# A change to a kernel

A Trainium2 kernel in Tile. Each change is traced through the code before it is run; then its result is given, and at the end why.

## The inputs

From the reference program:

~~~python
D_MODEL = 1024
BATCH = 1
SEQ = 512
DEPTH = 2
GRID_W = 64
CTX_LEN = 256
N_EVEN = (DEPTH + 1) // 2
N_ODD = DEPTH // 2
HEAD_DIM = 64
ATTN_HEADS = (D_MODEL // 2) // HEAD_DIM
ATTN_KV_HEADS = ATTN_HEADS // 4
ATTN_GROUP = ATTN_HEADS // ATTN_KV_HEADS
WINDOW = 128
ATTN_BLOCK = 128
ROPE_BASE = 10000.0
HGRN_EXPAND = 128
HGRN_WIDTH = D_MODEL // 2
HGRN_HEADS = HGRN_WIDTH // HGRN_EXPAND
HGRN_DK = HGRN_EXPAND
HGRN_DV = HGRN_EXPAND
CHUNK = 64
RET_HEADS = 4
RET_DK = D_MODEL // RET_HEADS
RET_DV = 2 * RET_DK
RET_BASE = 10000.0
FFN_HIDDEN = -(-8 * D_MODEL // (3 * 256)) * 256
A_Q = ATTN_HEADS * HEAD_DIM
A_KV = ATTN_KV_HEADS * HEAD_DIM
EVEN_PARTS = (('a_q', A_Q), ('a_k', A_KV), ('a_v', A_KV), ('b_q', HGRN_WIDTH), ('b_ff', HGRN_WIDTH),
              ('b_fb', HGRN_WIDTH), ('b_i', HGRN_WIDTH), ('b_g', HGRN_WIDTH))
EVEN_IN = A_Q + 2 * A_KV + 5 * HGRN_WIDTH
EVEN_OUT = A_Q + HGRN_HEADS * HGRN_DV
ODD_OUT = RET_HEADS * RET_DV
EPS = 1e-6
def setup_inputs(seed=0):
    out = dict(first_inputs(seed))
    for name, value in second_inputs(seed + 1).items():
        if name != "x":
            out[name + "_2"] = value
    return out
def setup_inputs(seed=0):
    import zlib
    import numpy as np
    out = dict(_drawn_inputs(seed))
    spreads = {}
    factors = {'norm_g': 3.002,
     'attn_qk_norm_g': 8.0,
     'attn_sink': 8.0,
     'hgrn_out_norm_g': 8.0,
     'hgrn_lb': 8.0,
     'conv_dw_b_2': 11.458,
     'conv_ln_b_2': 20.404,
     'diff_lambda_k2_2': 11.322,
     'post_mix_w_2': 4.056,
     'pre_mlp_w_2': 3.759,
     'post_mlp_w_2': 4.194,
     'conv_ln_w_2': 7.074,
     'diff_lambda_k1_2': 3.797,
     'diff_subln_w_2': 5.852,
     'delta_norm_w_2': 8.0}
    for name, (base, spread) in spreads.items():
        noise = np.random.default_rng([zlib.crc32(name.encode()), seed]).standard_normal(out[name].shape)
        drawn = base * np.exp(spread * noise) if base else spread * noise
        out[name] = jnp.asarray(drawn.astype(out[name].dtype))
    for name, factor in factors.items():
        out[name] = (out[name] * factor).astype(out[name].dtype)
    return out
~~~

## The kernel

This version passes the check below. Parts that the changes do not touch are left out, as marked.

~~~python
import math
from contextlib import ExitStack
import numpy as np
import concourse.bass as bass
import concourse.tile as tile
from concourse import mybir
F32 = mybir.dt.float32
F32R = mybir.dt.float32r
U32 = mybir.dt.uint32
I32 = mybir.dt.int32
AF = mybir.ActivationFunctionType
ALU = mybir.AluOpType
AX = mybir.AxisListType
PSUM = bass.MemoryType.PSUM
P = 128
D = 1024
KT = 8
SEQ = 512
CTX = 256
FFN = 2816
def shape_constants():
# ... lines 22 to 25 left out
    same = ch[:, None] == ch[None, :]
# ... lines 27 to 47 left out
    for v, w in enumerate((64, 32, 16)):
        blk = (i // w)[:, None] == (i // w)[None, :]
        if v < 2:
            hs, ht = (s % w) >= w // 2, (t % w) >= w // 2
# ... lines 52 to 57 left out
    tok = np.arange(SEQ)
# ... lines 59 to 86 left out
    dc[:, 0] = i[:, None] % 64 <= n64
    dc[:, 1] = i[:, None] % 64 >= n64
# ... lines 89 to 95 stand in the diff
    c["rrope"] = np.stack([np.cos(ang), np.sin(ang)], 1)
    lg = np.log(1.0 - 2.0 ** (-5.0 - np.arange(4)))
# ... lines 98 to 107 left out
class Kern:
    def __init__(self, tc, I, out, tap=None):
        self.tc, self.nc, self.I, self.out = tc, tc.nc, I, out
        self._tap = tap
        self.load = {"act": 0.0, "dve": 0.0, "pool": 0.0}
        self.np = 0
        self.pd = self.px = None
    def tap(self, name, ap):
        if self._tap is not None and name in self._tap:
# ... lines 117 to 121 left out
    def split(self, hi, lo, src, n, psum=False):
# ... lines 123 to 145 left out
    def sub(self, out, a, b, n, psum=False):
        self.tt(out, a, b, n, ALU.subtract, psum)
    def tt(self, out, a, b, n, op, psum=False):
        nc = self.nc
        e = self.pick(dve=70 + 1.04 * n) if psum else self.pick(dve=70 + 1.04 * n, pool=110 + 2.2 * n)
        (nc.vector if e == "dve" else nc.gpsimd).tensor_tensor(out=out, in0=a, in1=b, op=op)
# ... lines 152 to 169 left out
    def wsplit(self, src):
        _, a, b = src.shape
        hi = self.p_whl.tile([P, 1024], F32R, tag="wh", name="wh")
        lo = self.p_whl.tile([P, 1024], F32R, tag="wl", name="wl")
# ... lines 174 to 187 left out
    def dense_tok(self, w, cols, srcs, evac, kt=KT, banks=None):
        n = sum(c[1] for c in cols)
        kk = min(kt, 1024 // n)
        kr = min(kt, 2048 // n // kk * kk)
        subs = []
        for k0 in range(0, kt, kr):
            raw = self.wload(w, cols, k0 * P, min(kr, kt - k0))
            for a in range(0, raw.shape[1], kk):
                b = min(kk, raw.shape[1] - a)
                subs.append((k0 + a, b, self.wsplit(raw[:, a:a + b])))
        if banks:
            sh, sl, _ = srcs[0]
            pss = [b() for b in banks]
            for k0, b, (wh, wl) in subs:
                for t, ps in enumerate(pss):
                    for j in range(b):
                        k = k0 + j
                        self.mm3(ps[:, :n], sh[:, k, t * P:(t + 1) * P], sl[:, k, t * P:(t + 1) * P],
                                 wh[:, j], wl[:, j], k == 0, k == kt - 1)
            for t, ps in enumerate(pss):
                evac(t, ps[:, :n])
            return
        tt = 0
        for sh, sl, m in srcs:
            for t in range(m // P):
                ps = self.psum()
                for k0, b, (wh, wl) in subs:
                    for j in range(b):
                        k = k0 + j
                        self.mm3(ps[:, :n], sh[:, k, t * P:(t + 1) * P], sl[:, k, t * P:(t + 1) * P],
                                 wh[:, j], wl[:, j], k == 0, k == kt - 1)
                evac(tt, ps[:, :n])
                tt += 1
    def banks(self, es, dense, other=0):
        self.np += 1
        self.pd = es.enter_context(self.tc.tile_pool(name=f"pd{self.np}", bufs=dense, space=PSUM))
        self.px = es.enter_context(self.tc.tile_pool(name=f"px{self.np}", bufs=other, space=PSUM)) if other else None
    def psum(self, shape=None):
# ... lines 226 to 234 left out
        mm(ps, ah, bh, start=first, stop=False)
        mm(ps, ah, bl, start=False, stop=False)
        mm(ps, al, bh, start=False, stop=last)
# ... lines 238 to 253 left out
        ps = self.psx()
# ... lines 255 to 257 left out
        nc, I = self.nc, self.I
# ... lines 259 to 283 left out
        sg = pool.tile([P, 16], F32, tag="csg", name="csg")
# ... lines 285 to 299 left out
        ps = self.psum()
# ... lines 301 to 344 left out
        tt, ts = self.nc.vector.tensor_tensor, self.nc.vector.tensor_scalar
# ... lines 346 to 354 left out
    def rstd_bcast(self, pool, tiles, n, nfeat, eps, bufs=2, gtag=None, ps=None):
        nc = self.nc
        nt = n // P
        accs = []
        for i, xk in enumerate(tiles):
            if gtag:
                sq = pool.tile([P, n], F32, tag=gtag[0], name="sq", bufs=gtag[1])
            else:
                sq = pool.tile([P, n], F32, tag=f"sa{i}" if i < 2 else "sq", name="sq", bufs=1 if i < 2 else bufs)
            nc.scalar.activation(sq, xk, AF.Square)
            if i < 2:
                accs.append(sq)
            else:
                a = accs[i % 2]
                (nc.vector, nc.gpsimd)[i % 2].tensor_tensor(out=a, in0=a, in1=sq, op=ALU.add)
        alloc = ps or self.psx
        pss = alloc()
        bmm = self.bank()
        for t in range(nt):
            for i, a in enumerate(accs):
                bmm(pss[:, t:t + 1], a[:, t * P:(t + 1) * P], self.ones[:, 0:1],
                                 start=(i == 0), stop=(i == len(accs) - 1))
        v = pool.tile([P, nt], F32, tag="nv", name="nv", bufs=2)
        nc.vector.tensor_scalar(out=v, in0=pss[:, :nt], scalar1=1.0 / nfeat, scalar2=eps, op0=ALU.mult, op1=ALU.add)
        y = pool.tile([P, nt], F32, tag="ny", name="ny", bufs=2)
        self.newton_rsqrt(pool, y, v, [P, nt], "nt")
        dg = pool.tile([P, nt, P], F32, tag=gtag[0] if gtag else "ndg", name="ndg", bufs=gtag[1] if gtag else 1)
        ps = alloc()
        for t in range(nt):
            nc.vector.tensor_scalar(out=dg[:, t], in0=self.ident, scalar1=y[:, t:t + 1], scalar2=None, op0=ALU.mult)
            nc.tensor.matmul(ps[:, t * P:(t + 1) * P], self.ones, dg[:, t], start=True, stop=True)
        return ps[:, :n]
    def norm_mod(self, pool, x, n, gs, sh, hh, hl, eps=1e-6):
        nc = self.nc
        rs = self.rstd_bcast(pool, [x[:, k, :n] for k in range(KT)], n, D, eps)
# ... lines 390 to 401 left out
        nc, I = self.nc, self.I
# ... lines 403 to 430 left out
        nc, I = self.nc, self.I
        w = I["even_w_in"][0]
        st = {}
# ... lines 434 to 439 left out
            sg = pool.tile([P, 512], F32, tag="sg", name="sg", bufs=1)
# ... lines 441 to 556 left out
        nc, I = self.nc, self.I
# ... lines 558 to 574 left out
                t = pool.tile([P, 512], F32, tag="qkv", name="qkv", bufs=2)
# ... lines 576 to 582 left out
        qk = pool.tile([P, 6, 10, 64], F32, tag="qk", name="qk")
# ... lines 584 to 590 left out
        for tt in range(6):
# ... lines 592 to 605 left out
        for tt in (4, 5, 0, 1, 2, 3):
# ... lines 607 to 612 left out
                    b = pool.tile([P, 4, 64], F32, tag="rb", name="rb", bufs=2)[:, :nh]
# ... lines 614 to 642 left out
        Pt = pool.tile([P, 4, 640], F32, tag="P", name="P", bufs=1)
# ... lines 644 to 687 left out
        tk = slice(qt * P, qt * P + P)
# ... lines 689 to 697 left out
    def swiglu(self, l, pool, srcs, targets, chunk=4):
        nc, I = self.nc, self.I
# ... lines 700 to 702 left out
        off = [0, srcs[0][2]]
        def first(j0):
# ... lines 705 to 707 left out
            for jj in range(nt):
                sgs = {}
                def ev(j, i, ps, jj=jj, sgs=sgs):
                    n = ps.shape[1]
                    if j == 0:
                        sg = pool.tile([P, 512], F32, tag=f"fs{i}", name="fs", bufs=2)
# ... lines 714 to 717 left out
                    sg = sgs[i]
# ... lines 719 to 724 left out
        def second(j0, H):
            nt = min(chunk, ntile - j0)
            hs = [(H[0][:, :, off[i]:off[i] + s[2]], H[1][:, :, off[i]:off[i] + s[2]], s[2]) for i, s in enumerate(srcs)]
            self.out_proj(wo, P * j0, nt, hs, lambda ct, i, ps: self.add_gated(targets[i][0], targets[i][1], ct, ps, ps.shape[1]))
        H = first(0)
        for j0 in range(0, ntile, chunk):
            nxt = first(j0 + chunk) if j0 + chunk < ntile else None
            second(j0, H)
            H = nxt
# ... lines 734 to 795 left out
    def ret_out(self, h, pool, A, v, g):
# ... lines 797 to 799 left out
        ps = []
# ... lines 801 to 806 left out
        rs = self.rstd_bcast(pool, ps, 512, 512, 1e-6, gtag=("t", 5))
        oh = pool.tile([P, 4, 512], F32R, tag="Ah", name="oh")
        ol = pool.tile([P, 4, 512], F32R, tag="Al", name="ol")
        for d in range(4):
            gd = g[d // 2][:, d % 2]
# ... lines 812 to 816 left out
    def layer1(self):
        tc, nc, I, x, ctx = self.tc, self.nc, self.I, self.x, self.ctx
        with ExitStack() as st:
# ... lines 820 to 823 left out
            with tc.tile_pool(name="n2", bufs=1, side="right") as p_n:
# ... lines 825 to 832 left out
            qk = self.ret_qk(0, p, a, b)
            v = self.ret_v(0, p, a, b)
            gate = self.mpart(1, 0, 2)
            for h in range(4):
# ... lines 837 to 839 left out
                if h < 3:
                    v = self.ret_v(h + 1, p, a, b)
                    qk = self.ret_qk(h + 1, p, a, b)
# ... lines 843 to 845 left out
        with ExitStack() as st:
            self.banks(st, 8)
            p_h = st.enter_context(tc.tile_pool(name="h3", bufs=1, side="right"))
            hh = p_h.tile([P, KT, 512], F32R, tag="hh", name="hh")
            hl = p_h.tile([P, KT, 512], F32R, tag="hl", name="hl")
            p_f = st.enter_context(tc.tile_pool(name="ff1", bufs=1))
# ... lines 852 to 859 left out
    def gates(self, l, pool, hsrc):
        nc, I = self.nc, self.I
# ... lines 862 to 864 left out
        hh, hl, _ = hsrc
# ... lines 866 to 872 stand in the diff
            nc.tensor.transpose(pt[:, 24 * tt:24 * tt + 24], gf[:, tt * P:(tt + 1) * P], self.ident[:24, :24])
        pt3 = pt[:, :96].rearrange("p (a b) -> p a b", a=4)
        T = lambda n: pool.tile([P, 4, 12], F32, tag=n, name=n)
        beta, a, e, u, g = T("beta"), T("ga"), T("ge_"), T("gu"), T("gg")
        nc.scalar.activation(beta, pt3[:, :, 0:12], AF.Sigmoid)
# ... lines 878 to 880 left out
        bc = lambda t: t.unsqueeze(1).to_broadcast([P, 4, 12])
# ... lines 882 to 901 left out
        gc, egc, etl, beg = T("gc"), T("egc"), T("etl"), T("beg")
        for d in range(2):
            sl = slice(6 * d, 6 * d + 6)
# ... lines 905 to 908 left out
        nc.vector.tensor_tensor(out=beg, in0=beta, in1=egc, op=ALU.mult)
        gl = pool.tile([P, 3, 2, 4, 2], F32, tag="gl", name="gl")
# ... lines 911 to 917 stand in the diff
                    o = 16 * f + 8 * d + 2 * tt
                    mm(pg[:, o:o + 2], gb[:, tt], self.dm[:, 4, 0:2], start=True, stop=True)
        nc.scalar.activation(gl.rearrange("p f a b c -> p (f a b c)"), pg[:, :48], AF.Exp)
# ... lines 921 to 931 stand in the diff
                nc.vector.scalar_tensor_tensor(out=c[:, :511], in0=ps[:, 1:], scalar=w(2), in1=c[:, :511], op0=ALU.mult, op1=ALU.add)
                nc.scalar.activation(c, c, AF.Silu)
                self.load["dve"] += 1200
                self.load["act"] += 1000
                pt = self.psf([P, 4, P])
                for tt in range(4):
                    nc.tensor.transpose(pt[:, tt], c[:, tt * P:(tt + 1) * P], self.ident)
                self.evac(tok[z].rearrange("p a b c -> p a (b c)"), pt, 512)
            return g
        for z in range(3):
            self.dense_fm(self.I["w_in_2"][l], [(1664 + 384 * z + P * f, P)], [hsrc], ev(z))
        return tok
    def delta_prep(self, l, f, pool, tok, G):
        nc = self.nc
        mm = nc.tensor.matmul
# ... lines 947 to 953 stand in the diff
        y = pool.tile([P, 2, 4, 2], F32, tag="dy", name="dy")
# ... lines 955 to 957 left out
        b64 = lambda t: t.rearrange("p a b -> p (a b)").unsqueeze(2).to_broadcast([P, 8, 64])
        kq = pool.tile([P, 4, 2, P], F32, tag="kq", name="kq", bufs=2)
        for z, t in ((0, tk), (1, tq)):
# ... lines 961 to 964 left out
            self.evac(kq[:, :, z], pt, 512)
        hs = lambda d: slice(6 * d + 2 * f, 6 * d + 2 * f + 2)
# ... lines 967 to 973 stand in the diff
            pr = self.psx([P, 4, 2, 64])
            mm(pr, self.dm[:, 5], gd, start=True, stop=True)
            nc.vector.tensor_tensor(out=gd, in0=pr, in1=gb("gc", d), op=ALU.subtract)
            e = new("e0") if d == 0 else gd
            nc.vector.tensor_scalar(out=e, in0=gd, scalar1=0.0, scalar2=None, op0=ALU.min)
            nc.scalar.activation(e, e, AF.Exp)
            self.mul(flat(e), flat(e), self.dmc[:, d].unsqueeze(1).to_broadcast([P, 8, 64]), 512)
            E["q", d] = e
            if d == 0:
                E["k", 0] = e
                nc.vector.tensor_scalar(out=gd, in0=gd, scalar1=0.0, scalar2=None, op0=ALU.max)
                nc.scalar.activation(gd, gd, AF.Exp, scale=-1.0)
                self.mul(gd, gd, gb("beta", 0), 512)
                E["l"] = gd
            else:
                eb = new("eb")
                self.tt(eb, gb("beta", 1), eye, 512, ALU.mult)
                pr = self.psx([P, 4, 2, 64])
# ... lines 992 to 1000 stand in the diff
            for tt in range(4):
                for c in range(2):
                    cr = slice(64 * c, 64 * c + 64)
                    mm(pk[cr, :, tt], kq[r, tt, 0, cr], kq[r, tt, :, cr], start=True, stop=True)
            ev = lambda o, z, e: nc.vector.tensor_tensor(out=o[:, h], in0=pk[:, z], in1=e[:, :, h], op=ALU.mult)
            ev(L1, 0, E["l"])
            ev(KK[1], 0, E["k", 1])
            ev(KK[0], 0, E["k", 0])
# ... lines 1009 to 1037 stand in the diff
            nc.vector.tensor_tensor(out=t, in0=g[:, j + 1:, j:j + 1].to_broadcast([64, n, m]),
                                    in1=X[:, j:j + 1, :m].to_broadcast([64, n, m]), op=ALU.mult)
            nc.vector.tensor_tensor(out=X[:, j + 1:, :m], in0=X[:, j + 1:, :m], in1=t, op=ALU.subtract)
        self.load["dve"] += 25000
        nc.scalar.copy(g, X.rearrange("p a b -> p b a"))
# ... lines 1043 to 1064 stand in the diff
                s0 = 64 * c + 32 * d
                c0 = 64 * c + 32 * (1 - d)
                s_, c_ = slice(s0, s0 + 32), slice(c0, c0 + 32)
                sf, cf = slice(32 * d, 32 * d + 32), slice(32 * (1 - d), 32 * (1 - d) + 32)
                pq = self.psx([P, 2, 4, 32])
                for h in range(2):
                    for tt in range(4):
                        mm(pq[c_, h, tt], KK[s_, h, tt, cf], T[s_, 4 * h + tt], start=True, stop=True)
                if d == 0:
                    nc.vector.tensor_tensor(out=Q[c_], in0=pq[c_], in1=G["beta"][c_, :, hs].rearrange("p t h -> p h t").unsqueeze(3)
                                            .to_broadcast([32, 2, 4, 32]), op=ALU.mult)
                else:
                    nc.vector.tensor_copy(Q[c_], pq[c_])
                pz = self.psx([P, 2, 4, 32])
                for h in range(2):
                    for tt in range(4):
                        mm(pz[s_, h, tt], Q[c_, h, tt], Z[c_, 4 * h + tt, cf], start=True, stop=True)
                nc.vector.tensor_scalar(out=Z[s_, :, cf], in0=pz[s_].rearrange("p h t a -> p (h t) a"), scalar1=-1.0,
                                        scalar2=None, op0=ALU.mult)
            U = pool.tile([P, 4, 2, 64], F32, tag=f"U{d}", name="U")
# ... lines 1085 to 1103 left out
    def delta_scan(self, l, f, pool, psa, st, G):
        nc = self.nc
        mm = nc.tensor.matmul
        OI = [pool.tile([P, 4, 2, 2, 64], F32, tag=f"OI{d}", name="OI") for d in range(2)]
        kq = st["kq"]
        f2 = lambda t: t.rearrange("p a b -> p (a b)")
        for n in range(8):
            pas, vns = [None, None], [None, None]
            for d in range(2):
                ch = n if d == 0 else 7 - n
                tt, c = ch // 2, ch % 2
                cr = slice(64 * c, 64 * c + 64)
                U, kd, Aq, wT = st["U"][d], st["kd"][d], st["Aq"][d], st["wT"][d]
                S, Sn = self.S[d][n % 2], self.S[d][(n + 1) % 2]
                pa = psa.tile([P, 512], F32, tag="sA", name="sA")
                if n:
                    mm(pa[cr, 0:128], wT[:, tt, cr], S, start=True, stop=True)
                    mm(pa[cr, 256:384], kq[:, tt, 1, cr], S, start=True, stop=True)
                    vn = pool.tile([P, 2, 64], F32, tag=f"vn{d}", name="vn", bufs=2)
                    nc.vector.tensor_tensor(out=f2(vn[cr]), in0=f2(U[cr, tt]), in1=pa[cr, 0:128], op=ALU.subtract)
                    vn = vn[cr]
                else:
                    vn = U[cr, tt]
                    nc.gpsimd.memset(OI[d][cr, tt, 0], 0.0)
                if n < 7:
                    mm(pa[:, 128:256], f2(kd[cr, tt]), f2(vn), start=True, stop=True)
                for h in range(2):
                    mm(pa[cr, 384 + 64 * h:448 + 64 * h], Aq[cr, h, tt], vn[:, h], start=True, stop=True)
                if n < 7:
                    for h in range(2):
                        hr = slice(64 * h, 64 * h + 64)
                        pk = pa[hr, 128 + 64 * h:192 + 64 * h]
                        if n:
                            nc.vector.scalar_tensor_tensor(out=Sn[hr, hr], in0=S[hr, hr], scalar=G["gl"][hr, f, d, tt, c:c + 1],
                                                           in1=pk, op0=ALU.mult, op1=ALU.add)
                        else:
                            nc.vector.tensor_copy(Sn[hr, hr], pk)
                if n:
                    nc.scalar.copy(OI[d][cr, tt].rearrange("p a b c -> p (a b c)"), pa[cr, 256:512])
                else:
                    nc.scalar.copy(f2(OI[d][cr, tt, 1]), pa[cr, 384:512])
        self.load["dve"] += 8000
        self.load["act"] += 6000
        return OI
    def delta_out(self, l, f, pool, OI, zd, cat, G):
        nc = self.nc
        z = pool.tile([P, 4, 2, 64], F32, tag="o2", name="zt", bufs=3)
        nc.sync.dma_start(z.rearrange("p t a b -> p t (a b)"), zd[:, :, 128 * f:128 * f + 128])
        q = [OI[d][:, :, 0] for d in range(2)]
        for d in range(2):
            b = G["egc"][:, :, 6 * d + 2 * f:6 * d + 2 * f + 2].unsqueeze(3).to_broadcast([P, 4, 2, 64])
            self.tt(q[d], q[d], b, 512, ALU.mult)
            self.tt(q[d], q[d], OI[d][:, :, 1], 512, ALU.add)
        o = pool.tile([P, 4, 2, 64], F32, tag="o2", name="oo", bufs=3)
        self.tt(o, q[0], q[1], 512, ALU.add)
        self.head_norm(pool, o, self.dnw[:, l], 1e-6, 1.0, ("o2", 3))
        self.mul(o, o, z, 512)
        self.to_feature(pool, o, cat, ("o2", 3), self.psx)
    def head_norm(self, pool, o, wrow, eps, mult, tag):
        nc = self.nc
        sq = pool.tile([P, 4, 2, 64], F32, tag=tag[0], name="hsq", bufs=tag[1])
# ... lines 1165 to 1167 left out
        nc.scalar.activation(sq, o, AF.Square)
        nc.vector.tensor_reduce(out=ss, in_=f(sq), axis=AX.X, op=ALU.add)
# ... lines 1170 to 1173 left out
        self.mul(f(o), f(o), y.unsqueeze(2).to_broadcast([P, 8, 64]), 512)
        self.mul(f(o), f(o), wrow.unsqueeze(1).to_broadcast([P, 8, 64]), 512)
    def to_feature(self, pool, o, dst, tag, ps):
        pt = ps([P, 4, P])
        for tt in range(4):
# ... lines 1179 to 1182 left out
    def conv_proj(self, l, pool, hsrc, hd):
        nc = self.nc
# ... lines 1185 to 1191 stand in the diff
                nc.vector.tensor_tensor(out=keep[0], in0=ps, in1=keep[0], op=ALU.mult)
                nc.sync.dma_start(hd[:, keep["z"]], keep[0])
# ... lines 1194 to 1196 left out
    def conv_taps(self, l, pool, hd):
        nc = self.nc
        hp = pool.tile([P, 2, 544], F32, tag="hp", name="hp")
        nc.gpsimd.memset(hp[:, :, 0:15], 0.0)
        nc.gpsimd.memset(hp[:, :, 527:544], 0.0)
        nc.sync.dma_start(hp[:, :, 15:527], hd)
        acc = pool.tile([P, 2, 512], F32, tag="cacc", name="cacc")
        for z in range(2):
            w = lambda t: self.dw[:, l, t, z:z + 1]
            a = acc[:, z]
            bias = self.vec("conv_dw_b_2", 2 * l + z, 1)
            nc.scalar.activation(a, hp[:, z, 0:512], AF.Identity, bias=bias, scale=w(0))
            for t in range(1, 31):
                v = hp[:, z, t:t + 512]
# ... lines 1211 to 1217 stand in the diff
        self.load["dve"] += 31 * 600
        self.load["pool"] += 31 * 1200
        return acc
    def conv_norm(self, l, pool, acc, cat):
        nc = self.nc
        pm = self.psum()
        bmm = self.bank()
        for t in range(4):
            for z in range(2):
# ... lines 1227 to 1240 stand in the diff
            nc.scalar.activation(a, a, AF.Silu, bias=self.vec("conv_ln_b_2", 2 * l + z, 1))
            nc.sync.dma_start(cat[:, z], a)
    def diff_proj(self, l, pool, hsrc, qk):
        nc = self.nc
# ... lines 1245 to 1252 stand in the diff
                    self.load["act"] += 480
                    self.load["dve"] += 662
                    for g in range(4):
                        x = lo if (g % 2, g // 2)[z] else hi
                        nc.sync.dma_start(qk[f][z, g], x)
                self.dense_fm(self.I["w_in_2"][l], [(c0 + P * f, P)], [hsrc], ev)
# ... lines 1259 to 1270 stand in the diff
                for z in range(2):
                    r = 64 * h + 32 * m
                    nc.sync.dma_start(t[:, 512 * z:512 * z + 512].bitcast(F32), qk[f][z, :, r:r + 32])
                s["qk"].append(t)
            if h == 0:
                s["dv"] = pool.tile([P, 4, 2, 64], F32, tag="dv", name="dv", bufs=2)
                nc.sync.dma_start(s["dv"].rearrange("p t a b -> p t (a b)"), vd[:, :, 128 * f:128 * f + 128])
                s["o"] = pool.tile([P, 4, 2, 64], F32, tag="do", name="do", bufs=2)
            else:
                s["dv"], s["o"] = heads[hd - 1]["dv"], heads[hd - 1]["o"]
            s["sm"] = pool.tile([P, 4, 2], F32, tag="dsm", name="dsm", bufs=2)
            s["rs"] = pool.tile([P, 4, 2], F32, tag="drs", name="drs", bufs=2)
            s["mx"] = pool.tile([P, 4, 2], F32, tag="dmx", name="dmx", bufs=2)
        def scores(b):
            hd, qb = b // 4, b % 4
            if qb == 0:
                head(hd)
            s = heads[hd]
            if b % 2 == 0:
                blocks[b // 2] = (self.p_raw.tile([P, 2048], F32, tag="raw", name="dP").rearrange("p (q m c) -> p q m c", q=2, m=2),
                                  self.p_whl.tile([P, 1024], F32R, tag="wl", name="dat").bitcast(F32).rearrange("p (q k c) -> p q k c", q=2, k=4))
            pe = blocks[b // 2][0][:, b % 2]
# ... lines 1293 to 1298 left out
                nc.vector.tensor_tensor_reduce(out=pe[:, m], in0=ps, in1=s["bias"][:, o0:o0 + 512], scale=1.0, scalar=3.0e38,
                                               op0=ALU.add, op1=ALU.min, accum_out=mx)
# ... lines 1301 to 1303 left out
        def outputs(b):
            hd, qb = b // 4, b % 4
# ... lines 1306 to 1308 left out
            sm, rs = s["sm"][:, qb], s["rs"][:, qb]
# ... lines 1310 to 1318 left out
            if qb == 0:
                s["po"], s["bank"] = self.psum([P, 4, 64]), self.bank()
            for kb in range(4):
                s["bank"](s["po"][:, qb], at[:, kb], s["dv"][:, kb, h], start=kb == 0, stop=kb == 3)
            if qb == 3:
                o = s["o"]
                nc.vector.tensor_tensor(out=o[:, :, h], in0=s["po"], in1=s["rs"][:, :, 0:1].to_broadcast([P, 4, 64]), op=ALU.mult)
                if h == 1:
                    f = hd // 2
                    self.head_norm(pool, o, self.dsw[:, l], 1e-5, 1.0 - (0.8 - 0.6 * math.exp(-0.3 * l)), ("do", 2))
                    self.to_feature(pool, o, cat[:, 2 + f], ("do", 2), self.psum)
# ... lines 1330 to 1336 left out
    def second_consts(self, pool, tmp):
        nc, I = self.nc, self.I
        r = lambda ap: ap.rearrange("l a (r p) -> (l a r) p", p=P)
        T = lambda n, s: pool.tile(s, F32, tag=n, name=n)
        self.dm = T("dm", [P, 6, P])
# ... lines 1342 to 1349 stand in the diff
            t = T(n, [P, rows])
            nc.vector.tensor_copy(t, v)
            setattr(self, n, t.rearrange("p (l t c) -> p l t c", l=2, t=3 if n == "cw" else 31))
        self.dnw = T("dnw", [P, 2, 64])
# ... lines 1354 to 1361 stand in the diff
        pr = tmp.tile([P, 2, 2, 32], F32, tag="lamp", name="lamp")
# ... lines 1363 to 1365 left out
        nc.vector.tensor_reduce(out=sm, in_=pr, axis=AX.X, op=ALU.add)
        nc.scalar.activation(sm, sm, AF.Exp)
        self.nlam = T("nlam", [P, 2])
# ... lines 1369 to 1374 left out
    def post_add(self, pool, y, w):
        nc, x = self.nc, self.x
        rs = self.rstd_bcast(pool, [y[:, k] for k in range(KT)], SEQ, D, 1e-6)
        for k in range(KT):
            nc.vector.scalar_tensor_tensor(out=y[:, k], in0=y[:, k], scalar=w[:, k:k + 1], in1=rs, op0=ALU.mult, op1=ALU.mult)
            self.tt(x[:, k], x[:, k], y[:, k], 512, ALU.add)
    def second(self, l):
        tc, nc, I = self.tc, self.nc, self.I
        pd = self.p_dram
        w = I["w_in_2"][l]
        xs = pd.tile([P, KT, 512], F32, tag=f"xs{l}", name="xs")
        zd = pd.tile([P, 4, 384], F32, tag=f"zd{l}", name="zd")
        vd = pd.tile([P, 4, 384], F32, tag=f"vd{l}", name="vd")
        hd = pd.tile([P, 2, 512], F32, tag=f"hd{l}", name="hd")
        qk = [pd.tile([2, 4, P, 512], F32, tag=f"qk{l}{f}", name="qk") for f in range(3)]
        cat = pd.tile([P, KT, 512], F32, tag=f"cat{l}", name="cat")
# ... lines 1391 to 1393 left out
        cv = p_cv.enter_context(tc.tile_pool(name=f"cv{l}", bufs=1, side="right"))
        p_hs = ExitStack()
        p_h = p_hs.enter_context(tc.tile_pool(name=f"h4{l}", bufs=1, side="right"))
        hh = p_h.tile([P, KT, 512], F32R, tag="hh", name="hh")
        hl = p_h.tile([P, KT, 512], F32R, tag="hl", name="hl")
        with tc.tile_pool(name=f"n4{l}", bufs=1, side="right") as p_n:
            self.norm_plain(p_n, self.x, self.vec("pre_mix_w_2", KT * l, KT), hh, hl)
        nc.sync.dma_start(xs, self.x)
        self.p_x.close()
        if l == 0:
            p_2 = self.es.enter_context(tc.tile_pool(name="c2", bufs=1))
            with tc.tile_pool(name="c2t", bufs=1) as tmp:
                self.second_consts(p_2, tmp)
        psa = p_ps.enter_context(tc.tile_pool(name=f"sA{l}", bufs=2, space=PSUM))
        self.pf = p_ps.enter_context(tc.tile_pool(name=f"fx{l}", bufs=2, space=PSUM))
        hs = (hh, hl, 512)
# ... lines 1410 to 1412 left out
        for s in self.S:
            for t in s:
# ... lines 1415 to 1421 stand in the diff
                    nc.scalar.activation(t, ps, act)
                nc.sync.dma_start(dst[:, tt], t)
# ... lines 1424 to 1451 stand in the diff
        p_dl.close()
        p_ps.close()
        with ExitStack() as st:
            E = st.enter_context
# ... lines 1456 to 1458 left out
            self.banks(st, 8)
            y = E(tc.tile_pool(name=f"y{l}", bufs=1, side="right")).tile([P, KT, 512], F32, tag="y", name="y")
# ... lines 1461 to 1468 left out
            with tc.tile_pool(name=f"cc{l}", bufs=1) as pc:
                for r0, c0, kt in ((640, 5, 3), (0, 0, 2), (256, 2, 3)):
                    ch = pc.tile([P, 3, 512], F32R, tag="ch", name="ch", bufs=3)
                    cl = pc.tile([P, 3, 512], F32R, tag="cl", name="cl", bufs=3)
                    for k in range(kt):
                        t = pc.tile([P, 512], F32, tag="ct", name="ct", bufs=4)
# ... lines 1475 to 1477 left out
            with tc.tile_pool(name=f"n5{l}", bufs=1, side="right") as p_n:
# ... lines 1479 to 1488 left out
    def mlp(self, l, pool, hs, y, chunk=4):
        nc, I = self.nc, self.I
# ... lines 1491 to 1511 left out
        H = first(0)
        for j0 in range(0, 32, chunk):
            nxt = first(j0 + chunk) if j0 + chunk < 32 else None
            second(j0, H)
            H = nxt
    def run(self, upto=99):
        tc, nc, I = self.tc, self.nc, self.I
        with ExitStack() as es:
            E = es.enter_context
            self.es = es
            self.p_dram = E(tc.tile_pool(name="scratch", bufs=1, space=bass.MemoryType.DRAM))
            self.p_const = E(tc.tile_pool(name="const", bufs=1))
            self.p_raw = E(tc.tile_pool(name="raw", bufs=2))
            self.p_whl = E(tc.tile_pool(name="whl", bufs=4))
# ... lines 1526 to 1534 left out
            with tc.tile_pool(name="outp", bufs=2) as po, ExitStack() as st:
# ... lines 1536 to 1538 left out
    def layer0(self, es, upto):
        tc, nc, I = self.tc, self.nc, self.I
        xd = self.p_dram.tile([P, KT, 768], F32, tag="xd", name="xd")
        ps_a = ExitStack()
        self.banks(ps_a, 3, 3)
        self.po = ps_a.enter_context(tc.tile_pool(name="po", bufs=2, space=PSUM))
# ... lines 1545 to 1553 left out
        with tc.tile_pool(name="st", bufs=1) as p_s:
# ... lines 1555 to 1563 left out
        with tc.tile_pool(name="gla", bufs=1) as p_g:
            self.gla_consts(p_g)
            self.tap("hh", hh.bitcast(F32))
            for h in range(4):
                st = self.gla_proj(h, p_g, hsrc)
# ... lines 1569 to 1588 left out
        with tc.tile_pool(name="att", bufs=1, side="right") as p_a, tc.tile_pool(name="sc", bufs=2, space=PSUM) as p_sc:
            self.attn_consts(p_a)
            qkv = self.attn_load(p_a, qd)
# ... lines 1592 to 1623 left out
def body(tc, I, out, tap=None, upto=99):
# ... lines 1625 to 1632 left out
def kernel(**inputs):
# ... lines 1634 to 1636 left out
    arrays, I = {}, {}
    given = {name: np.ascontiguousarray(inputs[name]) for name in _INS}
    for name, a in [*given.items(), *(("k_" + k, v) for k, v in shape_constants().items())]:
# ... lines 1640 to 1646 stand in the diff
~~~

## The check

Each version is built for the chip and then run in the instruction-level simulator with its race detector on. The run must end, and the outputs must be finite and agree with the reference within bounds. A version can fail by a data race, a semaphore race, a deadlock, NaN or inf, wrong values, a read of memory that it has not written, or a refusal by the build. The simulator fills memory that was never written with NaN and refuses most reads of bytes that still belong to an earlier tile. Tile gives a tile its slot at its first write; tiles of one tag take their slots in the order in which the code first writes them, while other ready work may be reordered; a deadlock over slots is found when the kernel is built. The race detector takes semaphore waits and drains, with what follows from them, as order. Queue order serves between TensorE's matmuls and transposes, except in the row-tile case below; on another engine it does not order a compute instruction's write after an earlier compute instruction's read, whatever the distance. It also counts as data races, when nothing orders them, two engines on one PSUM bank and 32-partition quadrant, reads included; two matmuls from different row tiles of one tiling mode into one bank and quadrant; and two Pool instructions in which different Q7 cores both read or both write the same 16 partitions, the cores being counted from each operand's start partition. A wait on an engine's compute instruction covers its earlier compute instructions. Most reads of SBUF or PSUM bytes last written under another tensor's name are refused, padding included.

## Change 1, to the kernel above

~~~diff
--- before.py
+++ after.py
@@ -89,7 +89,7 @@
     dc[:, 2] = i[:, None] % 64 == n64
     c["dmc"] = dc.reshape(P, 192)
     c["eye32"] = np.tile(np.eye(32).reshape(1, 1024), (64, 1))
-    c["fm"] = np.stack([-(i // 32 % 2), -(i // 64)], 1)
+    c["half"] = np.stack([i % 64 < 32, i % 64 >= 32], 1)
     c["dist"] = -np.abs(np.arange(896)[None, :] - 384 - i[:, None])
     theta = 1.0 / (10000.0 ** np.linspace(0.0, 1.0, 128))
     ang = theta[:, None] * tok[None, :]
@@ -866,7 +866,7 @@
         ps = self.psum()
         for k in range(KT):
             self.mm3(ps[:24], wh[:, k], wl[:, k], hh[:, k], hl[:, k], k == 0, k == KT - 1)
-        gf = pool.tile([P, 512], F32, tag="E", name="gf", bufs=4)[:24]
+        gf = pool.tile([P, 512], F32, tag="E", name="gf", bufs=5)[:24]
         nc.vector.tensor_copy(gf, ps[:24])
         pt = self.psx()
         for tt in range(4):
@@ -911,7 +911,7 @@
         pg = self.psx()
         for f in range(3):
             for d in range(2):
-                gb = pool.tile([P, 4, P], F32, tag="E", name="gb", bufs=4)
+                gb = pool.tile([P, 4, P], F32, tag="E", name="gb", bufs=5)
                 src = g[:, :, 6 * d + 2 * f:6 * d + 2 * f + 2].unsqueeze(3).to_broadcast([P, 4, 2, 64])
                 self.tt(gb.rearrange("p t (h a) -> p t h a", h=2), src, self.ones4, 512, ALU.mult)
                 for tt in range(4):
@@ -921,11 +921,11 @@
         return dict(beta=beta, gc=gc, egc=egc, etl=etl, beg=beg, gl=gl)
     def delta_proj(self, l, f, pool, hsrc):
         nc = self.nc
-        tok = [pool.tile([P, 4, 2, 64], F32, tag="tok" + n, name="tok" + n) for n in "qkv"]
+        tok = [pool.tile([P, 4, 2, 64], F32, tag="tok" + n, name="tok" + n, bufs=1 if n == "q" else 2) for n in "qkv"]
         cw = self.cw[:, l]
         def ev(z):
             def g(j, i, ps):
-                c = pool.tile([P, 512], F32, tag="pc", name="pc", bufs=4)
+                c = pool.tile([P, 512], F32, tag="pc", name="pc", bufs=3)
                 w = lambda tap: cw[:, tap, 3 * z + f:3 * z + f + 1]
                 nc.scalar.activation(c, ps, AF.Copy, scale=w(1))
                 nc.vector.scalar_tensor_tensor(out=c[:, 1:], in0=ps[:, :511], scalar=w(0), in1=c[:, 1:], op0=ALU.mult, op1=ALU.add)
@@ -947,7 +947,7 @@
         tq, tk, tv = tok
         ss = pool.tile([P, 2, 4, 2], F32, tag="dss", name="dss")
         for z in range(2):
-            sq = pool.tile([P, 4, 2, 64], F32, tag="E", name="dsq", bufs=4)
+            sq = pool.tile([P, 4, 2, 64], F32, tag="E", name="dsq", bufs=5)
             nc.scalar.activation(sq, tok[z], AF.Square)
             nc.vector.tensor_reduce(out=ss[:, z], in_=sq, axis=AX.X, op=ALU.add)
         nc.vector.tensor_scalar(out=ss, in0=ss, scalar1=1e-6, scalar2=None, op0=ALU.add)
@@ -967,7 +967,7 @@
         gb = lambda n, d: G[n][:, :, hs(d)].unsqueeze(3).to_broadcast([P, 4, 2, 64])
         eye = self.dmc[:, 2].unsqueeze(1).unsqueeze(1).to_broadcast([P, 4, 2, 64])
         E = {}
-        new = lambda n: pool.tile([P, 4, 2, 64], F32, tag="E", name=n, bufs=4)
+        new = lambda n: pool.tile([P, 4, 2, 64], F32, tag="E", name=n, bufs=5)
         for d in range(2):
             gd = new("gd")
             self.tt(gd, gb("gc", d), eye, 512, ALU.mult)
@@ -992,9 +992,9 @@
                 mm(pr, self.dm[:, 5], eb, start=True, stop=True)
                 nc.vector.tensor_tensor(out=eb, in0=pr, in1=e, op=ALU.mult)
                 E["k", 1] = eb
-        KK = [pool.tile([P, 2, 4, 64], F32, tag=f"KK{d}", name="KK") for d in range(2)]
-        Aq = [pool.tile([P, 2, 4, 64], F32, tag=f"Aq{d}", name="Aq") for d in range(2)]
-        L1 = pool.tile([P, 2, 4, 64], F32, tag="L1", name="L1")
+        KK = [pool.tile([P, 2, 4, 64], F32, tag=f"KK{d}", name="KK", bufs=2) for d in range(2)]
+        Aq = [pool.tile([P, 2, 4, 64], F32, tag=f"Aq{d}", name="Aq", bufs=2) for d in range(2)]
+        L1 = pool.tile([P, 2, 4, 64], F32, tag="E", name="L1", bufs=5)
         for h in range(2):
             r = slice(64 * h, 64 * h + 64)
             pk = self.psx([P, 2, 4, 64])
@@ -1009,29 +1009,26 @@
             ev(Aq[0], 1, E["q", 0])
             ev(Aq[1], 1, E["q", 1])
         self.load["dve"] += 3400 + 1800
-        gd_ = self.p_dram.tile([P, 2, 512], F32, tag=f"gd{l}{f}", name="gdd")
+        gd_ = self.p_dram.tile([64 * 2080 + 2048], F32, tag=f"gd{l}{f}", name="gdd")
         for d, t in ((0, L1), (1, KK[1])):
-            nc.sync.dma_start(gd_[:, d], t.rearrange("p a b c -> p (a b c)"))
-        VB, kd = [], []
+            for c in range(2):
+                nc.sync.dma_start(self.dview(gd_, (4 * d + 2 * c) * 2080, [[64, 64], [8 * 2080, 8], [1, 64]]),
+                                  t[64 * c:64 * c + 64].rearrange("p a b c -> p (a b) c"))
+        kd = []
         for d in range(2):
-            v = pool.tile([P, 4, 2, 2, 64], F32, tag=f"VB{d}", name="VB")
-            self.tt(v[:, :, :, 0], tv, gb("beta", d), 512, ALU.mult)
-            self.tt(v[:, :, :, 1], tk, gb("beg", d), 512, ALU.mult)
-            k = pool.tile([P, 4, 2, 64], F32, tag=f"kd{d}", name="kd")
+            k = pool.tile([P, 4, 2, 64], F32, tag=f"kd{d}", name="kd", bufs=2)
             self.tt(k, tk, gb("etl", d), 512, ALU.mult)
-            VB.append(v)
             kd.append(k)
-        return dict(VB=VB, kd=kd, kq=kq, KK=KK, Aq=Aq, gd=gd_)
+        return dict(kd=kd, kq=kq, KK=KK, Aq=Aq, gd=gd_, tk=tk, tv=tv)
+    def dview(self, t, off, dims):
+        return bass.AP(tensor=t.tensor, offset=t.offset + off, ap=dims)
     def delta_solve(self, l, f, pool, st):
         nc = self.nc
         g = pool.tile([64, 32, 32], F32, tag="chG", name="chG")
         X = pool.tile([64, 32, 32], F32, tag="chX", name="chX")
         tmp = pool.tile([64, 256], F32, tag="chT", name="chT")
-        lanes = lambda d, c, b: slice(32 * d + 16 * c + 8 * b, 32 * d + 16 * c + 8 * b + 8)
-        blocks = [(d, c, b, 64 * c + 32 * b) for d in range(2) for c in range(2) for b in range(2)]
-        for d, c, b, o in blocks:
-            nc.sync.dma_start(g[lanes(d, c, b)], st["gd"][o:o + 32, d].rearrange("i (n j) -> n i j", n=8)[:, :, 32 * b:32 * b + 32])
-        nc.sync.dma_start(X.rearrange("p a b -> p (a b)"), self.I["k_eye32"])
+        nc.sync.dma_start(g, self.dview(st["gd"], 0, [[2080, 64], [64, 32], [1, 32]]))
+        nc.scalar.dma_start(X.rearrange("p a b -> p (a b)"), self.I["k_eye32"])
         for j in range(31):
             n, m = 31 - j, j + 1
             t = tmp[:, :n * m].rearrange("p (a b) -> p a b", a=n)
@@ -1043,22 +1040,30 @@
         xd = self.p_dram.tile([2, 64, 1024], F32, tag=f"xd{l}{f}", name="xd")
         nc.sync.dma_start(xd[0], X.rearrange("p a b -> p (a b)"))
         nc.sync.dma_start(xd[1], g.rearrange("p a b -> p (a b)"))
-        Z = [pool.tile([P, 8, 64], F32, tag=f"Z{d}", name="Z") for d in range(2)]
-        T = [pool.tile([P, 8, 32], F32, tag=f"Tb{d}", name="Tb") for d in range(2)]
-        for d in range(2):
-            nc.gpsimd.memset(Z[d], 0.0)
-        for d, c, b, o in blocks:
-            v = lambda x: xd[x, lanes(d, c, b)].rearrange("n (i j) -> i n j", i=32)
-            nc.sync.dma_start(Z[d][o:o + 32, :, 32 * b:32 * b + 32], v(1 - d))
-            if b == d:
-                nc.sync.dma_start(T[d][o:o + 32], v(d))
-        st["Z"], st["T"] = Z, T
+        st["xd"] = xd
     def delta_uw(self, l, f, pool, st, G):
         nc = self.nc
         mm = nc.tensor.matmul
         st["U"], st["wT"] = [], []
+        xd = st["xd"]
+        Zs = [pool.tile([P, 8, 64], F32, tag=f"Z{d}", name="Z") for d in range(2)]
+        Ts = [pool.tile([P, 8, 32], F32, tag=f"Tb{d}", name="Tb") for d in range(2)]
         for d in range(2):
-            Z, T, KK, VB = st["Z"][d], st["T"][d], st["KK"][d], st["VB"][d]
+            v = lambda x: self.dview(xd, x * 65536 + 4096 * d, [[32, P], [8192, 8], [1, 32]])
+            Zc = pool.tile([P, 8, 32], F32, tag="Q", name="Zc", bufs=2)
+            nc.sync.dma_start(Zc, v(1 - d))
+            nc.sync.dma_start(Ts[d], v(d))
+            self.tt(Zs[d].rearrange("p n (b j) -> p n b j", b=2), Zc.unsqueeze(2).to_broadcast([P, 8, 2, 32]),
+                    self.half.unsqueeze(1).unsqueeze(3).to_broadcast([P, 8, 2, 32]), 512, ALU.mult)
+        VBs = []
+        for d in range(2):
+            v = pool.tile([P, 4, 2, 2, 64], F32, tag=f"VB{d}", name="VB")
+            gb = lambda n: G[n][:, :, 6 * d + 2 * f:6 * d + 2 * f + 2].unsqueeze(3).to_broadcast([P, 4, 2, 64])
+            self.tt(v[:, :, :, 0], st["tv"], gb("beta"), 512, ALU.mult)
+            self.tt(v[:, :, :, 1], st["tk"], gb("beg"), 512, ALU.mult)
+            VBs.append(v)
+        for d in range(2):
+            Z, T, KK, VB = Zs[d], Ts[d], st["KK"][d], VBs[d]
             hs = slice(6 * d + 2 * f, 6 * d + 2 * f + 2)
             Q = pool.tile([P, 2, 4, 32], F32, tag="Q", name="Q", bufs=2)
             for c in range(2):
@@ -1185,7 +1190,7 @@
         keep = {}
         def ev(j, i, ps):
             if j % 2 == 0:
-                sg = pool.tile([P, 512], F32, tag="pc", name="csg", bufs=4)
+                sg = pool.tile([P, 512], F32, tag="pc", name="csg", bufs=3)
                 nc.scalar.activation(sg, ps, AF.Sigmoid)
                 keep[0] = sg
             else:
@@ -1211,7 +1216,7 @@
                 if z == 0:
                     nc.vector.scalar_tensor_tensor(out=a, in0=v, scalar=w(t), in1=a, op0=ALU.mult, op1=ALU.add)
                 else:
-                    m = pool.tile([P, 512], F32, tag="cm", name="cm", bufs=2)
+                    m = pool.tile([P, 512], F32, tag="cm", name="cm", bufs=1)
                     nc.scalar.activation(m, v, AF.Copy, scale=w(t))
                     nc.gpsimd.tensor_tensor(out=a, in0=a, in1=m, op=ALU.add)
         self.load["act"] += 31 * 480
@@ -1227,14 +1232,14 @@
                 bmm(pm[:, t:t + 1], acc[:, z, t * P:(t + 1) * P], self.ones[:, 0:1], start=z == 0, stop=z == 1)
         mu = pool.tile([P, 4], F32, tag="cmu", name="cmu")
         nc.vector.tensor_scalar(out=mu, in0=pm[:, :4], scalar1=1.0 / 256, scalar2=None, op0=ALU.mult)
-        dg = pool.tile([P, 4, P], F32, tag="cm", name="cdg", bufs=2)
+        dg = pool.tile([P, 4, P], F32, tag="cm", name="cdg", bufs=1)
         pb = self.psum()
         for t in range(4):
             nc.vector.tensor_scalar(out=dg[:, t], in0=self.ident, scalar1=mu[:, t:t + 1], scalar2=None, op0=ALU.mult)
             nc.tensor.matmul(pb[:, t * P:(t + 1) * P], self.ones, dg[:, t], start=True, stop=True)
         for z in range(2):
             nc.vector.tensor_tensor(out=acc[:, z], in0=acc[:, z], in1=pb, op=ALU.subtract)
-        rs = self.rstd_bcast(pool, [acc[:, 0], acc[:, 1]], 512, 256, 1e-5, gtag=("cm", 2), ps=self.psum)
+        rs = self.rstd_bcast(pool, [acc[:, 0], acc[:, 1]], 512, 256, 1e-5, gtag=("cm", 1), ps=self.psum)
         for z in range(2):
             a = acc[:, z]
             nc.vector.scalar_tensor_tensor(out=a, in0=a, scalar=self.vec("conv_ln_w_2", 2 * l + z, 1), in1=rs, op0=ALU.mult, op1=ALU.mult)
@@ -1245,8 +1250,8 @@
         for f in range(3):
             for z, scale, c0 in ((0, -float(np.float32(32 ** -0.5)), 512), (1, 1.0, 896)):
                 def ev(j, i, ps, f=f, z=z, scale=scale):
-                    hi = pool.tile([P, 512], F32, tag="pc", name="dhi", bufs=4)
-                    lo = pool.tile([P, 512], F32, tag="pc", name="dlo", bufs=4)
+                    hi = pool.tile([P, 512], F32, tag="pc", name="dhi", bufs=3)
+                    lo = pool.tile([P, 512], F32, tag="pc", name="dlo", bufs=3)
                     nc.scalar.activation(hi.bitcast(F32R), ps, AF.Copy, scale=scale)
                     nc.vector.scalar_tensor_tensor(out=lo.bitcast(F32R), in0=ps, scalar=scale, in1=hi,
                                                    op0=ALU.mult, op1=ALU.subtract)
@@ -1259,12 +1264,14 @@
     def diff(self, l, pool, qk, vd, cat, between):
         nc = self.nc
         heads, blocks = {}, {}
+        dist = pool.tile([P, 896], F32, tag="dist", name="dist")
+        nc.scalar.dma_start(dist, self.I["k_dist"])
         def head(hd):
             f, h = hd // 2, hd % 2
             slope = [2.0 ** -2, 2.0 ** -4, 2.0 ** -6, 2.0 ** -8, 2.0 ** -1, 2.0 ** -3][hd]
             s = heads[hd] = {}
             s["bias"] = pool.tile([P, 896], F32, tag="abias", name="abias", bufs=2)
-            nc.gpsimd.tensor_scalar(out=s["bias"], in0=self.dist, scalar1=-slope, scalar2=0.0, op0=ALU.mult, op1=ALU.add)
+            nc.gpsimd.tensor_scalar(out=s["bias"], in0=dist, scalar1=-slope, scalar2=0.0, op0=ALU.mult, op1=ALU.add)
             s["qk"] = []
             for m in range(2):
                 t = self.p_whl.tile([P, 1024], F32R, tag="wh", name="dqk")
@@ -1342,8 +1349,8 @@
         nc.scalar.dma_start(self.dm, I["k_dm"].rearrange("p (a b) -> p a b", a=6))
         self.dmc = T("dmc", [P, 3, 64])
         nc.scalar.dma_start(self.dmc, I["k_dmc"].rearrange("p (a b) -> p a b", a=3))
-        self.fm = T("fm", [P, 2])
-        nc.scalar.dma_start(self.fm, I["k_fm"])
+        self.half = T("half", [P, 2])
+        nc.scalar.dma_start(self.half, I["k_half"])
         self.ones4 = self.ones.unsqueeze(1).to_broadcast([P, 4, P]).rearrange("p t (h a) -> p t h a", h=2)
         for n, src, rows in (("cw", "delta_conv_w_2", 54), ("dw", "conv_dw_w_2", 124)):
             v = self.vec_rows(tmp, [r(I[src])], n + "r")
@@ -1354,8 +1361,6 @@
         nc.scalar.dma_start(self.dnw, I["delta_norm_w_2"].partition_broadcast(P))
         self.dsw = T("dsw", [P, 2, 64])
         nc.scalar.dma_start(self.dsw, I["diff_subln_w_2"].partition_broadcast(P))
-        self.dist = T("dist", [P, 896])
-        nc.scalar.dma_start(self.dist, I["k_dist"])
         lam = tmp.tile([P, 4, 2, 32], F32, tag="lam", name="lam")
         for i, n in enumerate(("q1", "k1", "q2", "k2")):
             nc.scalar.dma_start(lam[:, i], I[f"diff_lambda_{n}_2"].partition_broadcast(P))
@@ -1415,7 +1420,7 @@
                 nc.gpsimd.memset(t, 0.0)
         def park(dst, act=None):
             def ev(tt, ps):
-                t = pool.tile([P, 384], F32, tag="pc", name="pk", bufs=4)
+                t = pool.tile([P, 384], F32, tag="pc", name="pk", bufs=3)
                 if act is None:
                     self.evac(t, ps, 384)
                 else:
@@ -1424,28 +1429,37 @@
             return ev
         banks = [self.psum, self.psum, self.psf, self.psf]
         G = self.gates(l, pool, hs)
-        sd, tok = {}, {}
+        sd, tok, OI = {}, {}, {}
+        def prep(f):
+            sd[f] = self.delta_prep(l, f, pool, tok[f], G)
+            self.delta_solve(l, f, pool, sd[f])
+        def scan(f):
+            OI[f] = self.delta_scan(l, f, pool, psa, sd[f], G)
+        def out(f):
+            self.delta_out(l, f, rb, OI[f], zd, cat[:, 5 + f], G)
         tok[0] = self.delta_proj(l, 0, pool, hs)
+        prep(0)
+        tok[1] = self.delta_proj(l, 1, pool, hs)
+        prep(1)
         self.conv_proj(l, pool, hs, hd)
-        sd[0] = self.delta_prep(l, 0, pool, tok[0], G)
-        self.delta_solve(l, 0, pool, sd[0])
-        tok[1] = self.delta_proj(l, 1, pool, hs)
+        self.delta_uw(l, 0, pool, sd[0], G)
+        scan(0)
+        tok[2] = self.delta_proj(l, 2, pool, hs)
+        acc = self.conv_taps(l, cv, hd)
+        self.delta_uw(l, 1, pool, sd[1], G)
+        prep(2)
         self.dense_tok(w, [(2816, 384)], [hs], park(zd, AF.Silu), banks=banks)
-        for f in range(3):
-            self.delta_uw(l, f, pool, sd[f], G)
-            OI = self.delta_scan(l, f, pool, psa, sd[f], G)
-            if f < 2:
-                sd[f + 1] = self.delta_prep(l, f + 1, pool, tok[f + 1], G)
-                self.delta_solve(l, f + 1, pool, sd[f + 1])
-            self.delta_out(l, f, pool, OI, zd, cat[:, 5 + f], G)
-            if f == 0:
-                tok[2] = self.delta_proj(l, 2, pool, hs)
-                acc = self.conv_taps(l, cv, hd)
-                self.dense_tok(w, [(1280, 384)], [hs], park(vd), banks=banks)
-                self.diff_proj(l, pool, hs, qk)
-                p_hs.close()
+        self.dense_tok(w, [(1280, 384)], [hs], park(vd), banks=banks)
+        self.diff_proj(l, pool, hs, qk)
+        p_hs.close()
         p_rb = ExitStack()
         rb = p_rb.enter_context(tc.tile_pool(name=f"rb{l}", bufs=1, side="right"))
+        out(0)
+        scan(1)
+        out(1)
+        self.delta_uw(l, 2, pool, sd[2], G)
+        scan(2)
+        out(2)
         self.diff(l, rb, qk, vd, cat, lambda f: self.conv_norm(l, cv, acc, cat) if f == 0 else None)
         p_rb.close()
         p_cv.close()
@@ -1640,7 +1654,7 @@
         arrays[f"in_{name}_dram"] = a
         I[name] = nc.dram_tensor(f"in_{name}_dram", a.shape, mybir.dt.from_np(a.dtype), kind="ExternalInput").ap()
     out = nc.dram_tensor("out_0_dram", (1, SEQ, D), F32, kind="ExternalOutput").ap()
-    with tile.TileContext(nc) as tc:
+    with tile.TileContext(nc, schedule_with_timeline_sim=True) as tc:
         body(tc, I, out[0])
     r = run_bass_kernel_spmd(nc, [arrays], core_ids=[0])
     return r.results[0]["out_0_dram"]
~~~

### Trace

1. The hunks, in order.
 - `fm` becomes `half`, [128, 2].
 - Tag "E" goes from 4 to 5 slots (gf, gb, dsq, `new`), and L1 moves into it.
 - tokk and tokv get 2 slots, tokq keeps 1. "pc" goes from 4 to 3.
 - KK, Aq and kd get 2 slots each.
 - `gd_` becomes a flat DRAM tile of 135168 elements, reached through `dview`. `delta_solve` reads g in one DMA.
 - Z, T and VB are now built in `delta_uw`. Zc is put in tag "Q".
 - "cm" goes from 2 slots to 1 in `conv_taps`, in `conv_norm`, and in `gtag=("cm", 1)`.
 - `dist` moves into the `rb` pool.
 - `second` is reordered, and `out(f)` allocates in `rb`.
 - The TileContext gets `schedule_with_timeline_sim=True`.

2. `half`. `i % 64 < 32` is boolean, where `fm` was an integer array. Both are headed for an F32 tile. The conversion of the dictionary is in lines left out. The name `k_half` is made by the `"k_" + k` loop and is read after its DMA into `self.half`. No printed reader of `self.fm` remains.

3. Tag "E". In `delta_prep` the first writes run dsq, dsq, gd(0), e0, gd(1), eb, L1. At the `ev` calls the live tiles are gd(0) as E["l"], e0 as both E["q",0] and E["k",0], gd(1) as E["q",1], eb as E["k",1], and L1. That is five live tiles for five slots. The sixth and seventh tiles take the two dsq slots, whose last reads are the reductions at the top. This closes.

4. `gd_` layout. The write for (d, c) puts row i, matrix n, column j at (4d+2c)·2080 + 64i + 16640n + j. The read puts lane p, row i, column j at 2080p + 64i + j.
 - With p = 8n+4d+2c+b, b = 0 gives the upper-left block. b = 1 adds 2080 = 64·32 + 32, which is row 32, column 32.
 - Each written matrix spans 4096 elements and the spacing is 4160, so none overlap.
 - The last read is 2080·63 + 64·31 + 31 = 133055. The last write is 116480 + 12480 + 4095 = 133055. The size is 135168.
 - Every element read was written. The partition steps in later dims are on the DRAM side only, and the SBUF side starts with 64 partitions. Whether the builder takes a one-dimensional DRAM tile is not shown.

5. `xd` layout. `v(x)` starts at 65536x + 4096d with steps 32, 8192, 1. Partition q = 64c+32b+i gives lane offset 2c+b and row i. 4096d is 4d lanes and 8192 is 8 lanes, the same numbering as in step 4. Z is Zc times `half`, so partitions with q%64 < 32 keep columns 0..31 and the rest keep 32..63, which is the old block diagonal with its zeros. T is now filled in all blocks. The reader uses `T[s_]` with s0 = 64c+32d, the blocks the old code loaded. This closes.

6. Tag "Q", 2 slots: Zc(0), Zc(1), Q(0), Q(1), each 1 KiB. Q(0) waits for the multiply that reads Zc(0), which comes earlier and needs nothing of Q. This closes.

7. Slots in the new order of `second`: proj0, prep0, proj1, prep1, uw0, scan0, proj2, uw1, prep2, out0, scan1, out1, uw2, scan2, out2.
 - tokk third tile: takes the tile of f=0, last read in uw0, before proj2. tokq: last read in prep1.
 - KK, Aq, kd and kq third tiles in prep2: the f=0 tiles are last read in uw0 and scan0, both before it.
 - OI has one slot per d: out0 stands before scan1 and out1 before scan2.
 - U: uw1 follows scan0 and uw2 follows scan1.
 - All users of `hs` stand before `p_hs.close()`, and `rb` is opened before `out(0)` is called. No cycle here.

8. Tag "pc" with 3 slots. `conv_proj` holds one sg across a pair, `diff_proj` holds hi and lo, and `park` holds one. At most two are needed at once.

9. Space. The `pool` and constant changes are E +2, L1 −2, tok +4, pc −2, KK +4, Aq +4, kd +4, o2 −6, dist −3.5 and cm −2 KiB, about +2.5 KiB net. `rb` holds dist 3.5, abias 7, dv 4, do 4 and o2 6 KiB plus small tiles, about 25 KiB, against the 32 KiB that hh and hl leave. The full total cannot be formed, since other tags are left out.

10. Tag "cm" with 1 slot in `conv_taps`. m is written by ScalarE and read by the Pool add, then the next m. Each read precedes the next tile's first write, so this only serializes. `cdg` follows the last m and is read by the four matmuls into pb, which close before `rstd_bcast`.

11. "cm" inside `rstd_bcast`. The call passes `[acc[:, 0], acc[:, 1]]` with `gtag=("cm", 1)`. For i = 0, `sq = pool.tile([P, n], F32, tag=gtag[0], name="sq", bufs=gtag[1])` is written by Square and kept by `accs.append(sq)`. For i = 1 a second tile of the same tag is made, written by Square and also appended. Does anything free the first before the second is written? No read of sq0 stands between them. The only readers are the later `bmm(pss[:, t:t + 1], a[:, t * P:(t + 1) * P], ...)`, with t outside and i inside:
 - trip 0: (t0, sq0), (t0, sq1)
 - trip 1: (t1, sq0), (t1, sq1)
 - last trip: (t3, sq0), (t3, sq1)

 The slot of sq0 is released only after (t3, sq0). Square into sq1 waits for that slot. (t0, sq1) waits for that Square.

12. Could the scheduler run all four sq0 matmuls first and so escape? All eight write columns of one bank, each t being its own group with `start=(i == 0)`. The Trainium skill's PSUM page states that a `first_mm` clears the bits of the whole 2 KiB bank in the quadrants written, so running (t1, sq0) between (t0, sq0) and (t0, sq1) would make the latter overwrite the partial sum, if its start flag is issued as passed. The calls go through `bmm = self.bank()`, whose body is left out. Its separate use for groups that share a bank fits keeping them in code order, and two TensorE accesses of one bank are given queue order in any case. With that order, (t1..t3, sq0) stand behind (t0, sq1). The cycle is: Square(sq1) → slot release of sq0 → (t3, sq0) → (t0, sq1) → Square(sq1).

13. Does another count rescue it? The other `gtag` caller, `ret_out`, passes ("t", 5) for four tiles, and the old call here passed ("cm", 2) for two. The one slot holds fewer tiles than `accs` keeps. `conv_norm` is reached through the `between` lambda at f == 0 for each l, so the path is taken. `ndg`, also in "cm", comes after the sums and adds nothing.

14. Weighing. The layouts, the E tag and the new order close. The one-dimensional DRAM tile, the space total and the scheduler flag remain unseen risks. The one-slot "cm" with two squares live across interleaved matmuls is a slot cycle on every order that keeps the bank's matmuls in code order. It would be met while the kernel is built, before any value is computed. The forecast is a deadlock. The remaining doubt is whether `bank()` would let the sq0 matmuls go ahead.

Verdict before the run: it deadlocks (chance of passing: 12 in 100).

### Result

The version deadlocked.

~~~text
DeadlockException: Deadlock detected!
Tile drs_20886 (needed by I-20951, InstReciprocal from kernel.py::1317) is waiting for a slot of tag 'drs' (without tag= or offset=, a tile's tag is its name) of pool 'rb0' (bufs=2); all of that tag's slots are held by drs_20581, drs_20782.
Tile sq_20663 (needed by I-20664, InstActivation from kernel.py::364) is waiting for a slot of tag 'cm' of pool 'cv0' (bufs=1); all of that tag's slots are held by sq_20661.
If the tiles on a line above must be live at the same time, raise bufs= for their tag or give some of them another tag.
  line 1657, in kernel: with tile.TileContext(nc, schedule_with_timeline_sim=True) as tc:
~~~

## Trying a fix

Steps 11 and 12 found it: sq_20663 needs the only 'cm' slot of 'cv0', which sq_20661 keeps through the interleaved matmuls. The drs_20951 line likely follows from the stalled PSUM users. Both squares need slots; finished "o2" in `rb` supplies three without new space.

~~~diff
--- before.py
+++ after.py
@@ -353,5 +353,7 @@
             tt(out=a, in0=a, in1=h, op=ALU.mult)
             self.nc.vector.scalar_tensor_tensor(out=y, in0=a, scalar=1.5, in1=y, op0=ALU.add, op1=ALU.mult)
-    def rstd_bcast(self, pool, tiles, n, nfeat, eps, bufs=2, gtag=None, ps=None):
+    def rstd_bcast(self, pool, tiles, n, nfeat, eps, bufs=2, gtag=None, ps=None, gpool=None):
+        if gpool is None:
+            gpool = pool
         nc = self.nc
         nt = n // P
@@ -359,5 +361,5 @@
         for i, xk in enumerate(tiles):
             if gtag:
-                sq = pool.tile([P, n], F32, tag=gtag[0], name="sq", bufs=gtag[1])
+                sq = gpool.tile([P, n], F32, tag=gtag[0], name="sq", bufs=gtag[1])
             else:
                 sq = pool.tile([P, n], F32, tag=f"sa{i}" if i < 2 else "sq", name="sq", bufs=1 if i < 2 else bufs)
@@ -379,5 +381,5 @@
         y = pool.tile([P, nt], F32, tag="ny", name="ny", bufs=2)
         self.newton_rsqrt(pool, y, v, [P, nt], "nt")
-        dg = pool.tile([P, nt, P], F32, tag=gtag[0] if gtag else "ndg", name="ndg", bufs=gtag[1] if gtag else 1)
+        dg = gpool.tile([P, nt, P], F32, tag=gtag[0] if gtag else "ndg", name="ndg", bufs=gtag[1] if gtag else 1)
         ps = alloc()
         for t in range(nt):
@@ -1224,5 +1226,5 @@
         self.load["pool"] += 31 * 1200
         return acc
-    def conv_norm(self, l, pool, acc, cat):
+    def conv_norm(self, l, pool, tp, acc, cat):
         nc = self.nc
         pm = self.psum()
@@ -1233,5 +1235,5 @@
         mu = pool.tile([P, 4], F32, tag="cmu", name="cmu")
         nc.vector.tensor_scalar(out=mu, in0=pm[:, :4], scalar1=1.0 / 256, scalar2=None, op0=ALU.mult)
-        dg = pool.tile([P, 4, P], F32, tag="cm", name="cdg", bufs=1)
+        dg = tp.tile([P, 4, P], F32, tag="o2", name="cdg", bufs=3)
         pb = self.psum()
         for t in range(4):
@@ -1240,5 +1242,5 @@
         for z in range(2):
             nc.vector.tensor_tensor(out=acc[:, z], in0=acc[:, z], in1=pb, op=ALU.subtract)
-        rs = self.rstd_bcast(pool, [acc[:, 0], acc[:, 1]], 512, 256, 1e-5, gtag=("cm", 1), ps=self.psum)
+        rs = self.rstd_bcast(pool, [acc[:, 0], acc[:, 1]], 512, 256, 1e-5, gtag=("o2", 3), ps=self.psum, gpool=tp)
         for z in range(2):
             a = acc[:, z]
@@ -1461,5 +1463,5 @@
         scan(2)
         out(2)
-        self.diff(l, rb, qk, vd, cat, lambda f: self.conv_norm(l, cv, acc, cat) if f == 0 else None)
+        self.diff(l, rb, qk, vd, cat, lambda f: self.conv_norm(l, cv, rb, acc, cat) if f == 0 else None)
         p_rb.close()
         p_cv.close()
~~~

The two squares get separate slots of the three in "o2", and `cdg` and `ndg` rotate through the same tag. All are 2 KiB tiles, so no pool grows, and `out(2)` stands before `diff` and needs nothing from it. Left open are a second cause behind the `drs` line, the space total after the reorder, the flat DRAM tile and races that the deadlock hid. The passing side is somewhat the likelier. Chance of passing: 69 in 100.

The patched version passed the check.

The run confirms that separate slots for the two squares end the deadlock, and that `drs` at `bufs=2` needs no mending; that its line followed from stalled PSUM users stays a guess at left-out lines. The waiting tile in that line is drs_20886; 20951 is the number of the instruction that needs it. The patch cures the fault; it was not run on a chip. `conv_norm` gives up its one-slot "cm", and `cdg` now waits for "o2" tiles of `delta_out`. Two "cm" slots in `cv` are another place, with room untested.

## Why change 1 failed

The deciding rule is Tile's: a slot is freed only after all its tile's readers, so a tag needs as many slots as it has tiles live at once. The message shows the slot still held, and the code gives the order of the readers. The kernel before the change had the same loop, protected by `gtag=("cm", 2)`.

On a chip. The build stops while the instructions are being ordered, so no program exists and nothing reaches a chip.

The trace in hindsight. The forecast was right, and for the real cause. Step 11 decided it, with step 12 closing the escape by reordering. The recounts hold: 133055 for the last read and the last write of `gd_`, 135168 for its size, five live "E" tiles, about +2.5 KiB net, about 25 KiB for `rb`. Step 12 rested on the unprinted body of `bank()`, and step 13 on the unprinted call of `between`. The result shows that the path is taken and that the first square's matmuls did not all go ahead. The patched version, which keeps them, settles for the build and simulator the one-dimensional DRAM tile, the scheduler flag and the new order of `second`. The trace named no second fault.

To carry over. When a change lowers the `bufs` of a tag that is also handed to a helper, count how many tiles of that tag are live at once in the helper, kept in a list or not, and check whether the last reader of an earlier tile must wait for the write of a later one, as it does in an interleaved consumer loop.
